# A change to a kernel

A Trainium2 kernel in Tile. Each change is traced through the code before it is run; then its result is given, and at the end why.

## The inputs

From the reference program:

~~~python
D_MODEL = 1024
BATCH = 1
SEQ = 256
DEPTH = 1
SSM_WIDTH = D_MODEL // 2
SSM_GROUP = 16
SSM_GROUPS = SSM_WIDTH // SSM_GROUP
SSM_STATE = 64
DT_MIN = 1e-3
DT_MAX = 1e-1
ATTN_HEADS = 8
HEAD_DIM = 64
ATTN_WIDTH = ATTN_HEADS * HEAD_DIM
MOBA_BLOCK = 256
MOBA_TOPK = 3
Q_CHUNK = 16
D_FF = 4 * D_MODEL
RMS_EPS = 1e-6
NEG_INF = -1e30
IN_COLS = SSM_WIDTH + 3 * ATTN_WIDTH + 2 * D_MODEL
kernel_name = "hybrid_s5_moba_gated_block"
_drawn_inputs = setup_inputs
def setup_inputs(seed: int = 0) -> dict:
    key = jax.random.key(seed)
    ks = jax.random.split(key, 24)
    f32 = jnp.float32
    def nrm(k, shape, scale):
        return jax.random.normal(k, shape, f32) * scale
    def gain(k):
        return 1.0 + 0.01 * jax.random.normal(k, (DEPTH, D_MODEL), f32)
    x = jax.random.normal(ks[0], (BATCH, SEQ, D_MODEL), f32)
    lam_re = -0.5 + 0.01 * jax.random.normal(ks[1], (DEPTH, SSM_GROUPS, SSM_STATE), f32)
    lam_im = (math.pi * jnp.arange(SSM_STATE, dtype=f32))[None, None, :] \
        + 0.01 * jax.random.normal(ks[2], (DEPTH, SSM_GROUPS, SSM_STATE), f32)
    log_dt = jax.random.uniform(ks[3], (DEPTH, SSM_GROUPS), f32,
                                minval=math.log(DT_MIN), maxval=math.log(DT_MAX))
    return {
        "x": x,
        "g_pre_mix": gain(ks[4]),
        "w_in": nrm(ks[5], (DEPTH, D_MODEL, IN_COLS), D_MODEL ** -0.5),
        "lam_re": lam_re,
        "lam_im": lam_im,
        "log_dt": log_dt,
        "b_re": nrm(ks[6], (DEPTH, SSM_GROUPS, SSM_STATE, SSM_GROUP), (2 * SSM_GROUP) ** -0.5),
        "b_im": nrm(ks[7], (DEPTH, SSM_GROUPS, SSM_STATE, SSM_GROUP), (2 * SSM_GROUP) ** -0.5),
        "c_re": nrm(ks[8], (DEPTH, SSM_GROUPS, SSM_GROUP, SSM_STATE), (2 * SSM_STATE) ** -0.5),
        "c_im": nrm(ks[9], (DEPTH, SSM_GROUPS, SSM_GROUP, SSM_STATE), (2 * SSM_STATE) ** -0.5),
        "d_skip": nrm(ks[10], (DEPTH, SSM_WIDTH), 1.0),
        "w_glu": nrm(ks[11], (DEPTH, SSM_WIDTH, SSM_WIDTH), SSM_WIDTH ** -0.5),
        "b_glu": nrm(ks[12], (DEPTH, SSM_WIDTH), 0.01),
        "w_branch_a": nrm(ks[13], (DEPTH, SSM_WIDTH, D_MODEL), SSM_WIDTH ** -0.5),
        "w_branch_b": nrm(ks[14], (DEPTH, ATTN_WIDTH, D_MODEL), ATTN_WIDTH ** -0.5),
        "w_out": nrm(ks[15], (DEPTH, D_MODEL, D_MODEL), D_MODEL ** -0.5),
        "g_post_mix": gain(ks[16]),
        "g_pre_ffn": gain(ks[17]),
        "w_ff1": nrm(ks[18], (DEPTH, D_MODEL, D_FF), D_MODEL ** -0.5),
        "w_ff2": nrm(ks[19], (DEPTH, D_FF, D_MODEL), D_FF ** -0.5),
        "g_post_ffn": gain(ks[20]),
    }
def setup_inputs(seed=0):
    import zlib
    import numpy as np
    out = dict(_drawn_inputs(seed))
    spreads = {}
    factors = {'g_pre_mix': 5.971,
     'lam_re': 200.0,
     'b_glu': 62.422,
     'g_post_mix': 200.0,
     'g_pre_ffn': 200.0,
     'g_post_ffn': 200.0,
     'lam_im': 35.56,
     'log_dt': 40.056,
     'b_re': 50.28,
     'b_im': 50.416,
     'c_re': 50.008,
     'c_im': 49.168}
    for name, (base, spread) in spreads.items():
        noise = np.random.default_rng([zlib.crc32(name.encode()), seed]).standard_normal(out[name].shape)
        drawn = base * np.exp(spread * noise) if base else spread * noise
        out[name] = __import__('jax').numpy.asarray(drawn.astype(out[name].dtype))
    for name, factor in factors.items():
        out[name] = (out[name] * factor).astype(out[name].dtype)
    return out
~~~

## The kernel

This version passes the check below.

~~~python
from contextlib import ExitStack
import numpy as np
import concourse.bass as bass
import concourse.tile as tile
from concourse import mybir
from concourse._compat import with_exitstack
F32 = mybir.dt.float32
F32R = mybir.dt.float32r
I32 = mybir.dt.int32
AF = mybir.ActivationFunctionType
ALU = mybir.AluOpType
AX = mybir.AxisListType
PSUM = bass.MemoryType.PSUM
P = 128
T = 256
D = 1024
KT = D // P
NI = 16
L = 4
NB = T // L
EPS = 1e-6
NEG = -1e30
MAGIC = 12582912.0
TWO_PI = 6.283185307179586
C1 = 6.28125
C2 = 0.0019350051879882812
C3 = 3.019916e-07
C23 = TWO_PI - C1
PI_IN = 3.1415925
NOSYNC = mybir.DependencyInfo(mybir.DependencyClass.NoSync, mybir.DependencyReason.DATA)
HALVES = ((slice(0, 64), slice(0, 16)), (slice(64, 128), slice(16, 32)))
def bcast(t, n):
    return t.unsqueeze(2).to_broadcast([P, t.shape[1], n])
def interleave(*gens):
    gens = list(gens)
    while gens:
        for g in list(gens):
            if next(g, "end") == "end":
                gens.remove(g)
def pair_b(t):
    return t.unsqueeze(1).to_broadcast([P, 2, T])
class Background:
    def __init__(self):
        self.tasks = []
        self.now = 0
    def add(self, gen):
        self.tasks.append([gen, 0])
    def run(self, budget):
        self.now += 1
        for t in list(self.tasks):
            first = True
            while (budget > 0 or first) and t[1] <= self.now:
                first = False
                c = next(t[0], None)
                if c is None:
                    self.tasks.remove(t)
                    break
                if isinstance(c, tuple):
                    t[1] = self.now + c[1]
                else:
                    budget -= c
    def done(self, gen):
        return all(t[0] is not gen for t in self.tasks)
    def finish(self, gen):
        for t in list(self.tasks):
            if t[0] is gen:
                for _ in gen:
                    pass
                self.tasks.remove(t)
@with_exitstack
def tile_hybrid_block(ctx, tc, a, out, taps=None):
    nc = tc.nc
    taps = taps or {}
    def after(later, earlier):
        tc.add_manual_dep(later.ins, earlier.ins.name, NOSYNC, reason="order")
    def tap(name, t):
        if name in taps:
            nc.sync.dma_start(out=taps[name], in_=t)
    const = ctx.enter_context(tc.tile_pool(name="const", bufs=1))
    wts = ctx.enter_context(tc.tile_pool(name="wts", bufs=1))
    small = ctx.enter_context(tc.tile_pool(name="small", bufs=2))
    ps_acc = ctx.enter_context(tc.tile_pool(name="ps_acc", bufs=4, space=PSUM))
    ps_aux = ctx.enter_context(tc.tile_pool(name="ps_aux", bufs=4, space=PSUM))
    def acc():
        t = ps_acc.tile([P, 2, T], F32, name="acc")
        return t
    def aux(shape=(P, 2, T)):
        t = ps_aux.tile(list(shape), F32, name="aux", tag="aux")
        return t
    W_IN = ("ssm", "k", "q", "v", "ga0", "ga1", "gb0", "gb1")
    srcs = {n: a["w_in"][c] for c, n in enumerate(W_IN)}
    srcs.update(glu=a["w_glu"], ba0=a["w_ba"][0], ba1=a["w_ba"][1], bb0=a["w_bb"][0], bb1=a["w_bb"][1],
                wo0=a["w_out"][0], wo1=a["w_out"][1])
    G = 8
    for g in range(G):
        srcs["ff1_%d" % g] = a["w_ff1"][g]
        srcs["ff2_%d" % g] = a["w_ff2"][g]
    order = list(W_IN) + ["bb0", "glu", "bb1", "ba0", "ba1", "wo0", "wo1", "ff1_0"]
    for g in range(1, G):
        order += ["ff1_%d" % g, "ff2_%d" % (g - 1)]
    order.append("ff2_%d" % (G - 1))
    pieces = []
    for n in order:
        flat = srcs[n].rearrange("p k n -> p (k n)")
        pieces += [flat[:, c:c + 1024] for c in range(0, flat.shape[1], 1024)]
    RAW, HL, BUDGET = 3, 5, 1.6
    raws, hls = [], []
    bg = Background()
    state = {"i": 0}
    def load(upto):
        while len(raws) < min(upto, len(pieces)):
            j = len(raws)
            raw = wts.tile([P, 1024], F32, name="w_raw", bufs=RAW)
            raws.append(raw)
            for c in ((0, 512), (512, 1024)) if j == 0 else ((0, 1024),):
                nc.sync.dma_start(out=raw[:, c[0]:c[1]], in_=pieces[j][:, c[0]:c[1]])
    def split_piece(upto):
        while len(hls) < min(upto, len(pieces)):
            j = len(hls)
            load(j + 1)
            hi, lo = hl_tiles()
            nc.scalar.activation(hi, raws[j], AF.Copy)
            nc.vector.tensor_sub(lo, raws[j], hi.bitcast(F32))
            load(j + 1 + RAW)
    def hl_tiles():
        hi = wts.tile([P, 1024], F32R, name="w_hi", bufs=HL)
        lo = wts.tile([P, 1024], F32R, name="w_lo", bufs=HL)
        hls.append((hi, lo))
        return hi, lo
    def split_half(j, h):
        hi, lo = hl_tiles() if h == 0 else hls[j]
        cs = slice(512 * h, 512 * h + 512)
        nc.scalar.activation(hi[:, cs], raws[j][:, cs], AF.Copy)
        nc.vector.tensor_sub(lo[:, cs], raws[j][:, cs], hi[:, cs].bitcast(F32))
    def piece(budget=BUDGET, ahead=3):
        i = state["i"]
        state["i"] += 1
        split_piece(i + 1 + ahead)
        bg.run(budget)
        return hls[i]
    def three(o, wh, wl, xh, xl, start, stop):
        nc.tensor.matmul(o, lhsT=wh, rhs=xh, start=start, stop=False)
        nc.tensor.matmul(o, lhsT=wh, rhs=xl, start=False, stop=False)
        nc.tensor.matmul(o, lhsT=wl, rhs=xh, start=False, stop=stop)
    def chunk(kts, xh, xl, get=acc, budget=BUDGET, tail=False):
        ps = [get(), get()]
        for kp in range(kts // 2):
            hi, lo = piece(budget)
            last = kp == kts // 2 - 1
            km = ([(k2, m) for m in range(4) for k2 in range(2)] if tail and last
                  else [(k2, m) for k2 in range(2) for m in range(4)])
            for k2, m in km:
                kt = 2 * kp + k2
                ws = slice(512 * k2 + P * m, 512 * k2 + P * m + P)
                three(ps[m // 2][:, m % 2, :], hi[:, ws], lo[:, ws], xh[:, kt, :], xl[:, kt, :],
                      start=(kt == 0 and m % 2 == 0), stop=(kt == kts - 1 and m % 2 == 1))
        return ps
    spar = const.tile([P, 3, NI], F32, name="spar")
    cols = const.tile([P, 36], F32, name="cols")
    shp = const.tile([P, 448], F32, name="shp")
    dsk = const.tile([32, NI, 32], F32, name="dsk")
    nc.scalar.dma_start(out=cols, in_=a["cols"])
    nc.scalar.dma_start(out=spar, in_=a["spar"])
    nc.gpsimd.dma_start(out=shp, in_=a["shp"])
    nc.gpsimd.dma_start(out=dsk, in_=a["dskip"])
    g_pre, g_post, g_pre_f, g_post_f = (cols[:, 8 * i:8 * i + 8] for i in range(4))
    b_glu = cols[:, 32:36]
    ident = shp[:, 0:128]
    mask = shp[:, 128:384]
    aidx = shp[:, 384:448]
    ones = const.tile([P, 2], F32, name="ones")
    nc.vector.memset(ones, 1.0)
    mhalf = const.tile([P, 2], F32, name="mhalf")
    nc.vector.memset(mhalf, -0.5)
    half_pi = const.tile([P, 1], F32, name="half_pi")
    nc.vector.memset(half_pi, 1.5707963267948966)
    warm = const.tile([P, 1], F32, name="warm")
    nc.scalar.activation(warm, half_pi, AF.Sin)
    def add_sums(ss, sq, first, last):
        for tt in range(2):
            nc.tensor.matmul(ss[:, tt:tt + 1], lhsT=sq[:, tt * P:(tt + 1) * P], rhs=ones[:, 0:1],
                             start=(first and tt == 0), stop=(last and tt == 1))
    def rstd_col(ss):
        ms = small.tile([P, 2], F32, name="ms")
        nc.vector.tensor_scalar(ms, ss, 1.0 / D, EPS, op0=ALU.mult, op1=ALU.add)
        rc = small.tile([P, 2], F32, name="rc", bufs=1)
        nc.gpsimd.tensor_tensor(rc, ms, mhalf, op=ALU.pow)
        return rc
    def rstd_rows(rc, get=None):
        pb = (get or aux)()
        for tt in range(2):
            nc.tensor.matmul(pb[:, 0, tt * P:(tt + 1) * P], lhsT=rc[:, tt:tt + 1].to_broadcast([P, P]),
                             rhs=ident, start=(tt == 0), stop=(tt == 1))
        return pb[:, 0, :]
    def split(hi, lo, src):
        nc.scalar.activation(hi, src, AF.Copy)
        nc.vector.tensor_sub(lo, src, hi.bitcast(F32))
    gates = ctx.enter_context(tc.tile_pool(name="gates", bufs=1))
    sg = [gates.tile([P, KT, T], F32, name="sg%d" % i) for i in range(2)]
    phase1 = ExitStack()
    qkv = phase1.enter_context(tc.tile_pool(name="qkv", bufs=1))
    qT = qkv.tile([P, 4, T], F32, name="qT")
    kT = qkv.tile([P, 4, T], F32, name="kT")
    v_tok = qkv.tile([P, 2, 512], F32, name="v_tok")
    u = qkv.tile([P, 4, L, NB], F32, name="u", tag="uv")
    xh = qkv.tile([P, KT, T], F32R, name="xh")
    xl = qkv.tile([P, KT, T], F32R, name="xl")
    att = Attention(nc, phase1.enter_context(tc.tile_pool(name="att", bufs=1)), mask, ident, aux)
    s5_pool = ExitStack()
    sp = s5_pool.enter_context(tc.tile_pool(name="s5", bufs=1))
    s5 = S5(nc, sp, aux, ident, aidx, half_pi, dsk, sg[1], tap)
    s5.load(a["bc"])
    xT = sp.tile([P, KT, T], F32, name="xT", tag="Tl")
    nc.sync.dma_start(out=xT[:, 0, :], in_=a["x"][:, 0, :])
    load(1)
    nc.sync.dma_start(out=xT[:, 1, :], in_=a["x"][:, 1, :])
    for j in range(1, 4):
        nc.sync.dma_start(out=xT[:, 2 * j:2 * j + 2, :], in_=a["x"][:, 2 * j:2 * j + 2, :])
        load(j + 1 if j < 3 else 3)
    xw = sp.tile([P, 2, 2, T], F32, name="xw", tag="tA")
    xsum = xw[:, 0]
    def x_tile(kt):
        nc.scalar.activation(xh[:, kt, :], xT[:, kt, :], AF.Copy, scale=g_pre[:, kt:kt + 1])
        nc.vector.scalar_tensor_tensor(xl[:, kt, :], in0=xT[:, kt, :], scalar=g_pre[:, kt:kt + 1],
                                       in1=xh[:, kt, :].bitcast(F32), op0=ALU.mult, op1=ALU.subtract)
    def x_square(j):
        sq = xw[:, 1] if j else xsum
        x2 = xT[:, 2 * j:2 * j + 2, :]
        nc.gpsimd.tensor_tensor(sq, x2, x2, op=ALU.mult)
        if j:
            nc.gpsimd.tensor_tensor(xsum, xsum, sq, op=ALU.add)
    x_tile(0)
    split_half(0, 0)
    x_tile(1)
    split_half(0, 1)
    for j in range(4):
        x_square(j)
        s5.zero(j)
        if 0 < j < 3:
            x_tile(2 * j)
            x_tile(2 * j + 1)
            split_piece(j + 1)
        if j == 1:
            s5.exp_dt(spar)
    s5.angles()
    x_tile(6)
    x_tile(7)
    def x_norm():
        yield "lag", 3
        ss = aux((P, 2))
        for m in range(2):
            add_sums(ss, xsum[:, m, :], first=(m == 0), last=(m == 1))
        state["rs_c"] = rstd_col(ss)
        yield 0.1
    rs_b = small.tile([P, T], F32, name="rs_b", tag="rs_b", bufs=1)
    xn_task = x_norm()
    bg.add(xn_task)
    yv = {}
    def s5_first():
        s5.sines()
        yield "lag", 2
        s5.powers()
        yield "lag", 1
        yield from s5.matrices(sp.tile([P, 2, NI, 32], F32, name="B0", tag="Tl"))
        yield from s5.rotation(0)
        yield from s5.rotation(1)
    first_task = s5_first()
    bg.add(first_task)
    ps = chunk(KT, xh, xl)
    bg.finish(xn_task)
    rs_c = state["rs_c"]
    nc.scalar.activation(rs_b, rstd_rows(rs_c), AF.Copy)
    for m in range(4):
        nc.vector.tensor_tensor(u[:, m].rearrange("p b a -> p a b"),
                                ps[m // 2][:, m % 2, :].rearrange("p (a b) -> p a b", b=L),
                                rs_b.rearrange("p (a b) -> p a b", b=L), op=ALU.mult)
    tap("u", u)
    def s5_rest():
        for q in range(4):
            for be in range(4):
                nc.sync.dma_start(out=s5.U4[32 * be:32 * be + 32, q::4, :],
                                  in_=u[32 * q:32 * q + 32, :, 3 - be, :])
                if be % 2 and q < 2:
                    yield "lag", 1
        while not bg.done(first_task):
            yield "lag", 1
        yield "lag", 3
        yield from s5.transposes()
        yield from s5.states(0)
        yield from s5.local()
        yield from s5.outputs(0)
        yield from s5.states(1)
        yield from s5.outputs(1)
        yield "lag", 2
        yv["v"] = v = qkv.tile([P, 4, L, NB], F32, name="v", tag="uv")
        for b in range(4):
            for q in range(4):
                nc.sync.dma_start(out=v[32 * q:32 * q + 32, :, b, :], in_=s5.y[32 * b:32 * b + 32, q::4, :])
            yield 1.0
    s5_task = s5_rest()
    bg.add(s5_task)
    def evac(dst, ps):
        for j in range(2):
            nc.vector.tensor_tensor(dst[:, 2 * j:2 * j + 2, :], ps[j], pair_b(rs_b), op=ALU.mult)
    evac(kT, chunk(KT, xh, xl))
    evac(qT, chunk(KT, xh, xl))
    att_task = att.run(qT, kT, v_tok)
    bg.add(att_task)
    pv = [acc(), acc()]
    pvf = [t.rearrange("p a b -> p (a b)") for t in pv]
    for kp in range(4):
        hi, lo = piece()
        for k2 in range(2):
            kt = 2 * kp + k2
            ws = slice(512 * k2, 512 * k2 + 512)
            for tt in range(2):
                ts = slice(tt * P, tt * P + P)
                nc.tensor.matmul(pvf[tt], lhsT=xh[:, kt, ts], rhs=hi[:, ws], start=(kt == 0), stop=False)
                nc.tensor.matmul(pvf[tt], lhsT=xh[:, kt, ts], rhs=lo[:, ws], start=False, stop=False)
                nc.tensor.matmul(pvf[tt], lhsT=xl[:, kt, ts], rhs=hi[:, ws], start=False, stop=(kt == KT - 1))
    for tt in range(2):
        nc.scalar.activation(v_tok[:, tt, :], pvf[tt], AF.Copy, scale=rs_c[:, tt:tt + 1])
    def gate(g, c):
        ps = chunk(KT, xh, xl)
        for j in range(2):
            s = sg[g][:, 4 * c + 2 * j:4 * c + 2 * j + 2, :]
            nc.vector.tensor_tensor(s, ps[j], pair_b(rs_b), op=ALU.mult)
    def sigmoid(g, c):
        for j in range(2):
            s = sg[g][:, 4 * c + 2 * j:4 * c + 2 * j + 2, :]
            nc.scalar.activation(s, s, AF.Sigmoid)
    for g in range(2):
        for c in range(2):
            gate(g, c)
    bg.finish(s5_task)
    bg.finish(att_task)
    s5_pool.close()
    yb_h, yb_l = att.yb_h, att.yb_l
    v = yv["v"]
    tap("vT", v)
    mid = phase1.enter_context(tc.tile_pool(name="mid", bufs=1))
    v_h = mid.tile([P, 4, T], F32R, name="v_h")
    v_l = mid.tile([P, 4, T], F32R, name="v_l")
    ya_h = mid.tile([P, 4, T], F32R, name="ya_h")
    ya_l = mid.tile([P, 4, T], F32R, name="ya_l")
    mg_h = mid.tile([P, KT, T], F32R, name="mg_h")
    mg_l = mid.tile([P, KT, T], F32R, name="mg_l")
    vf = v.rearrange("p m b a -> p m (b a)")
    for j in range(2):
        js = slice(2 * j, 2 * j + 2)
        split(v_h[:, js, :], v_l[:, js, :], vf[:, js, :])
    def branch_b(c):
        pb = chunk(4, yb_h, yb_l)
        for j in range(2):
            s = sg[1][:, 4 * c + 2 * j:4 * c + 2 * j + 2, :]
            nc.vector.tensor_tensor(s, pb[j], s, op=ALU.mult)
    sigmoid(1, 0)
    branch_b(0)
    sigmoid(1, 1)
    ps = chunk(4, v_h, v_l)
    sigmoid(0, 0)
    sigmoid(0, 1)
    for m in range(4):
        sgl = mid.tile([P, L, NB], F32, name="sgl", bufs=2)
        nc.scalar.activation(sgl.rearrange("p b a -> p (b a)"), ps[m // 2][:, m % 2, :], AF.Sigmoid,
                             bias=b_glu[:, m:m + 1])
        nc.vector.tensor_tensor(sgl, sgl, v[:, m], op=ALU.mult)
        split(ya_h[:, m, :].rearrange("p (a b) -> p b a", b=L),
              ya_l[:, m, :].rearrange("p (a b) -> p b a", b=L), sgl)
    branch_b(1)
    for c in range(2):
        pa = chunk(4, ya_h, ya_l)
        for j in range(2):
            ms = slice(4 * c + 2 * j, 4 * c + 2 * j + 2)
            nc.vector.tensor_tensor(sg[0][:, ms, :], pa[j], sg[0][:, ms, :], op=ALU.mult)
            nc.vector.tensor_tensor(sg[0][:, ms, :], sg[0][:, ms, :], sg[1][:, ms, :], op=ALU.add)
            split(mg_h[:, ms, :], mg_l[:, ms, :], sg[0][:, ms, :])
    mix, xres = sg[1], sg[0]
    nc.sync.dma_start(out=xres, in_=a["x"])
    msum = small.tile([P, T], F32, name="msum", bufs=1)
    def square_sums(ss, m, src, dst, g):
        sq = small.tile([P, T], F32, name="sq1", bufs=3)
        nc.scalar.activation(sq, src, AF.Square)
        if dst is not None:
            nc.scalar.activation(dst, src, AF.Copy, scale=g[:, m:m + 1])
        if m == 0:
            nc.gpsimd.tensor_copy(msum, sq)
        elif m < 6:
            nc.gpsimd.tensor_tensor(msum, msum, sq, op=ALU.add)
        else:
            if m == 6:
                add_sums(ss, msum, first=True, last=False)
            add_sums(ss, sq, first=False, last=(m == 7))
    ss = None
    for c in range(2):
        ps = chunk(KT, mg_h, mg_l, tail=(c == 1))
        if c == 1:
            ss = aux((P, 2))
        for m in range(4):
            square_sums(ss, 4 * c + m, ps[m // 2][:, m % 2, :], mix[:, 4 * c + m, :], g_post)
    rm = rstd_rows(rstd_col(ss))
    phase1.close()
    ffn = ctx.enter_context(tc.tile_pool(name="ffn", bufs=1))
    hf = ffn.tile([P, KT, T], F32, name="hf")
    h_h = ffn.tile([P, KT, T], F32R, name="h_h")
    h_l = ffn.tile([P, KT, T], F32R, name="h_l")
    def residual(m):
        nc.vector.tensor_tensor(mix[:, m, :], mix[:, m, :], rm, op=ALU.mult)
        eng = nc.gpsimd if m else nc.vector
        eng.tensor_tensor(hf[:, m, :], mix[:, m, :], xres[:, m, :], op=ALU.add)
    def weigh(m):
        nc.scalar.activation(h_h[:, m, :], hf[:, m, :], AF.Copy, scale=g_pre_f[:, m:m + 1])
        nc.vector.scalar_tensor_tensor(h_l[:, m, :], in0=hf[:, m, :], scalar=g_pre_f[:, m:m + 1],
                                       in1=h_h[:, m, :].bitcast(F32), op0=ALU.mult, op1=ALU.subtract)
    for m in range(3):
        residual(m)
    for m in range(KT):
        weigh(m)
        if m + 3 < KT:
            residual(m + 3)
    rh_b = small.tile([P, T], F32, name="rh_b", tag="rs_b", bufs=1)
    def ff_norm():
        ss = acc()[:, 0, 0:2]
        for m in range(6):
            square_sums(ss, m, hf[:, m, :], None, None)
        yield "lag", 2
        for m in (6, 7):
            square_sums(ss, m, hf[:, m, :], None, None)
        yield "lag", 1
        rc = rstd_col(ss)
        yield "lag", 1
        nc.scalar.activation(rh_b, rstd_rows(rc, acc), AF.Copy)
    def ff1(g):
        return chunk(KT, h_h, h_l, get=aux)
    def hidden(ps):
        f_h = ffn.tile([P, 4, T], F32R, name="f_h", bufs=2)
        f_l = ffn.tile([P, 4, T], F32R, name="f_l", bufs=2)
        for j in range(2):
            js = slice(2 * j, 2 * j + 2)
            r = ffn.tile([P, 2, T], F32, name="r", bufs=2)
            nc.vector.scalar_tensor_tensor(r, in0=ps[j], scalar=0.0, in1=pair_b(rh_b),
                                           op0=ALU.max, op1=ALU.mult)
            nc.scalar.activation(f_h[:, js, :], r, AF.Square)
            nc.gpsimd.tensor_tensor(r, r, r, op=ALU.mult)
            nc.vector.tensor_sub(f_l[:, js, :], r, f_h[:, js, :].bitcast(F32))
        return f_h, f_l
    def ff2(g, f_h, f_l):
        last = g == G - 1
        ws = [piece() for _ in range(4)] if last else None
        for k, m in ([(k, m) for m in range(8) for k in range(4)] if last
                     else [(k, m) for k in range(4) for m in range(8)]):
            if not last and m == 0:
                hi, lo = piece()
            elif last:
                hi, lo = ws[k]
            s = slice(P * m, P * m + P)
            three(po[m // 2][:, m % 2, :], hi[:, s], lo[:, s], f_h[:, k, :], f_l[:, k, :],
                  start=(g == 0 and k == 0 and m % 2 == 0), stop=(last and k == 3 and m % 2 == 1))
    norm_task = ff_norm()
    ps = ff1(0)
    bg.add(norm_task)
    ps1 = ff1(1)
    bg.finish(norm_task)
    po = [acc() for _ in range(4)]
    f = hidden(ps)
    for g in range(1, G):
        if g > 1:
            ps1 = ff1(g)
        ff2(g - 1, *f)
        f = hidden(ps1)
    ff2(G - 1, *f)
    fg = sg[0]
    ss = aux((P, 2))
    for m in range(KT):
        square_sums(ss, m, po[m // 2][:, m % 2, :], fg[:, m, :], g_post_f)
    rf = rstd_rows(rstd_col(ss))
    for m in range(KT):
        nc.vector.tensor_tensor(fg[:, m, :], fg[:, m, :], rf, op=ALU.mult)
        eng = nc.gpsimd if m % 2 else nc.vector
        eng.tensor_tensor(fg[:, m, :], fg[:, m, :], hf[:, m, :], op=ALU.add)
        if m % 2:
            nc.sync.dma_start(out=out[:, m - 1:m + 1, :], in_=fg[:, m - 1:m + 1, :])
class S5:
    def __init__(self, nc, sp, aux, ident, aidx, half_pi, dsk, spare, tap):
        self.nc, self.sp, self.aux, self.ident, self.aidx, self.tap = nc, sp, aux, ident, aidx, tap
        self.half_pi, self.dsk, self.spare, self.E = half_pi, dsk, spare, {}
        self.U4 = sp.tile([P, NI, NB], F32, name="U4")
        self.bc = sp.tile([P, 4, NI, 16], F32, name="bc", tag="bcy")
        self.B4 = [sp.tile([P, NI, 4, 32], F32, name="B4%d" % j) for j in range(2)]
        self.CA = [sp.tile([P, NI, 5, 32], F32, name="CA%d" % j) for j in range(2)]
        self.cnt = 0
    def zero(self, part):
        self.nc.gpsimd.memset((self.B4 + self.CA)[part], 0.0)
    def load(self, bc):
        self.nc.gpsimd.dma_start(out=self.bc, in_=bc)
    def sm(self, dt=F32):
        self.cnt += 1
        t = self.sp.tile([P, NI], dt, name="sm%d" % self.cnt)
        return t
    def ts(self, o, i, s1, s2, o0, o1):
        self.nc.vector.tensor_scalar(o, i, s1, s2, op0=o0, op1=o1)
    def tt(self, o, x, y, op, eng=None):
        (eng or self.nc.vector).tensor_tensor(o, x, y, op=op)
    def stt(self, o, x, c, y, o0, o1):
        self.nc.vector.scalar_tensor_tensor(o, in0=x, scalar=c, in1=y, op0=o0, op1=o1)
    def exp(self, o, x):
        sm, ts, tt, stt = self.sm, self.ts, self.tt, self.stt
        xc, n, r, p, h, s1, s2 = sm(), sm(), sm(), sm(), sm(), sm(I32), sm(I32)
        yield ts(xc, x, -104.0, 89.0, ALU.max, ALU.min)
        yield ts(n, xc, 1.4426950408889634, MAGIC, ALU.mult, ALU.add)
        yield ts(n, n, MAGIC, None, ALU.subtract, ALU.bypass)
        yield stt(r, n, -0.693359375, xc, ALU.mult, ALU.add)
        yield ts(h, n, 0.5, MAGIC, ALU.mult, ALU.add)
        yield stt(r, n, 2.12194440e-4, r, ALU.mult, ALU.add)
        yield ts(h, h, MAGIC, None, ALU.subtract, ALU.bypass)
        yield ts(p, r, 1.0 / 5040, None, ALU.mult, ALU.bypass)
        yield tt(n, n, h, ALU.subtract)
        yield stt(p, p, 1.0 / 720, r, ALU.add, ALU.mult)
        yield ts(s1, h, 127.0, 8388608.0, ALU.add, ALU.mult)
        yield stt(p, p, 1.0 / 120, r, ALU.add, ALU.mult)
        yield ts(s2, n, 127.0, 8388608.0, ALU.add, ALU.mult)
        for c in (1.0 / 24, 1.0 / 6, 0.5, 1.0):
            yield stt(p, p, c, r, ALU.add, ALU.mult)
        yield stt(o, p, 1.0, s1.bitcast(F32), ALU.add, ALU.mult)
        yield tt(o, o, s2.bitcast(F32), ALU.mult)
    def exp_dt(self, spar):
        self.lr, self.li, ldt = spar[:, 0, :], spar[:, 1, :], spar[:, 2, :]
        self.den, t0 = self.sm(), self.sm()
        self.dt = self.sm()
        def den():
            yield self.tt(self.den, self.lr, self.lr, ALU.mult)
            yield self.tt(t0, self.li, self.li, ALU.mult)
            yield self.tt(self.den, self.den, t0, ALU.add)
            yield self.nc.vector.reciprocal(self.den, self.den)
        interleave(self.exp(self.dt, ldt), den())
    def angles(self):
        sm, ts, tt, stt = self.sm, self.ts, self.tt, self.stt
        x, th, k, self.ph, self.mag = sm(), sm(), sm(), sm(), sm()
        psi, kk, self.hi, self.lo, self.r4 = sm(), sm(), sm(), sm(), sm()
        ph, hi = self.ph, self.hi
        def reduce():
            yield ts(k, th, 1.0 / TWO_PI, MAGIC, ALU.mult, ALU.add)
            yield ts(k, k, MAGIC, None, ALU.subtract, ALU.bypass)
            yield stt(ph, k, -C1, th, ALU.mult, ALU.add)
            yield stt(ph, k, -C2, ph, ALU.mult, ALU.add)
            yield stt(ph, k, -C3, ph, ALU.mult, ALU.add)
            yield ts(ph, ph, PI_IN, -PI_IN, ALU.min, ALU.max)
            yield ts(kk, ph, 4.0 / TWO_PI, MAGIC, ALU.mult, ALU.add)
            yield ts(kk, kk, MAGIC, None, ALU.subtract, ALU.bypass)
            yield ts(psi, ph, 4.0, None, ALU.mult, ALU.bypass)
            yield stt(psi, kk, -C1, psi, ALU.mult, ALU.add)
            yield stt(psi, kk, -C23, psi, ALU.mult, ALU.add)
            yield ts(hi, psi, 12288.0, None, ALU.add, ALU.bypass)
            yield ts(hi, hi, 12288.0, None, ALU.subtract, ALU.bypass)
            yield tt(self.lo, psi, hi, ALU.subtract)
        tt(th, self.li, self.dt, ALU.mult)
        tt(x, self.lr, self.dt, ALU.mult)
        interleave(reduce(), self.exp(self.mag, x))
        tt(self.r4, self.mag, self.mag, ALU.mult)
        tt(self.r4, self.r4, self.r4, ALU.mult)
    def sines(self):
        nc, sm = self.nc, self.sm
        self.sh, self.ch, ab = sm(), sm(), sm()
        nc.scalar.activation(self.sh, self.ph, AF.Sin, scale=0.5)
        nc.scalar.activation(ab, self.ph, AF.Abs)
        nc.scalar.activation(self.ch, ab, AF.Sin, scale=-0.5, bias=self.half_pi)
    def powers(self):
        sm, ts, tt, stt = self.sm, self.ts, self.tt, self.stt
        self.are = are = self.sp.tile([P, 5, NI], F32, name="are")
        self.aim = aim = self.sp.tile([P, 5, NI], F32, name="aim")
        cs, sn = sm(), sm()
        nr, t0, t1, cre, cim = sm(), sm(), sm(), sm(), sm()
        lr, li, den = self.lr, self.li, self.den
        stt(cs, self.sh, -2.0, self.sh, ALU.mult, ALU.mult)
        stt(sn, self.sh, 2.0, self.ch, ALU.mult, ALU.mult)
        stt(are[:, 1], cs, 1.0, self.mag, ALU.add, ALU.mult)
        tt(aim[:, 1], self.mag, sn, ALU.mult)
        def coef():
            yield ts(nr, are[:, 1], -1.0, None, ALU.add, ALU.bypass)
            yield tt(t1, aim[:, 1], li, ALU.mult)
            yield tt(cre, nr, lr, ALU.mult)
            yield tt(cim, aim[:, 1], lr, ALU.mult)
            yield tt(cre, cre, t1, ALU.add)
            yield tt(t0, nr, li, ALU.mult)
            yield tt(cre, cre, den, ALU.mult)
            yield tt(cim, cim, t0, ALU.subtract)
            yield tt(cim, cim, den, ALU.mult)
        def power(d):
            x0, x1 = d // 2, d - d // 2
            t2, t3, t4, t5 = sm(), sm(), sm(), sm()
            yield tt(t2, are[:, x0], are[:, x1], ALU.mult)
            yield tt(t3, aim[:, x0], aim[:, x1], ALU.mult)
            yield tt(t4, are[:, x0], aim[:, x1], ALU.mult)
            yield tt(t5, aim[:, x0], are[:, x1], ALU.mult)
            yield tt(are[:, d], t2, t3, ALU.subtract)
            yield tt(aim[:, d], t4, t5, ALU.add)
        interleave(coef(), power(2))
        interleave(power(3), power(4))
        self.cre, self.cim = cre, cim
    def matrices(self, B0):
        nc, sp, tt = self.nc, self.sp, self.tt
        G = nc.gpsimd
        are, aim, cre, cim, B4, CA = self.are, self.aim, self.cre, self.cim, self.B4, self.CA
        br, bi, cr, ci = (self.bc[:, j] for j in range(4))
        V = nc.vector
        w1 = sp.tile([P, 4, NI, 16], F32, name="w1", tag="tC")
        w2 = self.spare[:, 0:2, :].rearrange("p s (i c) -> p s i c", c=16)
        bbr, bbi = w1[:, 0], w1[:, 1]
        tmp = {G: (w1[:, 2], w1[:, 3]), V: (w2[:, 0], w2[:, 1])}
        def combine(eng, o, x, ax, y, ay, op, swap=False):
            p0, p1 = tmp[eng]
            tt(p0, x, bcast(ax, 16), ALU.mult, eng)
            tt(p1, y, bcast(ay, 16), ALU.mult, eng)
            if swap:
                p0, p1 = p1, p0
            if len(o) == 1:
                tt(o[0], p0, p1, op, eng)
            else:
                for d, (pp, cc) in zip(o, HALVES):
                    tt(d, p0[pp], p1[pp], op, eng)
        def halves(t, be):
            return [t[pp, :, be, cc] for pp, cc in HALVES]
        nci = ci
        nc.scalar.activation(nci, ci, AF.Copy, scale=-1.0)
        combine(G, [bbr], br, cre, bi, cim, ALU.subtract)
        combine(V, [bbi], bi, cre, br, cim, ALU.add)
        for j, src in ((0, cr), (1, nci)):
            for d, (pp, cc) in zip(halves(CA[j], 0), HALVES):
                nc.scalar.activation(d, src[pp], AF.Copy)
        yield 1.0
        self.B0 = [B0[:, j] for j in range(2)]
        for j, src in ((0, bbr), (1, bbi)):
            for d, (pp, cc) in zip(halves(B4[j], 0), HALVES):
                nc.scalar.activation(d, src[pp], AF.Copy)
            nc.scalar.activation(self.B0[j], B4[j][:, :, 0, :], AF.Copy)
        for be in (1, 2, 3):
            combine(G, halves(B4[0], be), bbr, are[:, be], bbi, aim[:, be], ALU.subtract)
            combine(V, halves(B4[1], be), bbi, are[:, be], bbr, aim[:, be], ALU.add)
            yield 1.4
        for d in (1, 2, 3, 4):
            combine(G, halves(CA[0], d), cr, are[:, d], nci, aim[:, d], ALU.add)
            combine(V, halves(CA[1], d), cr, aim[:, d], nci, are[:, d], ALU.subtract, swap=True)
            yield 1.4
    def transposes(self):
        nc, B4 = self.nc, self.B4
        self.y = self.sp.tile([P, NI, NB], F32, name="y", tag="bcy")
        self.B4T = B4T = [t.rearrange("p i b c -> p i (b c)") for t in B4]
        for i4 in range(4):
            for j in range(2):
                tp = self.aux((P, 4, P))
                for i in range(4):
                    nc.tensor.transpose(tp[:, i, :], B4T[j][:, 4 * i4 + i, :], self.ident)
                nc.scalar.activation(B4T[j][:, 4 * i4:4 * i4 + 4, :], tp, AF.Copy)
            yield 0.6
        self.tap("B4T0", B4T[0])
    def local(self):
        nc, CA = self.nc, self.CA
        pt = self.aux((P, 4, P))
        for ct in range(4):
            for j in range(3):
                for q in range(4):
                    ii = 4 * ct + q
                    o = pt[32 * q:32 * q + 32, ct, :]
                    if j < 2:
                        nc.tensor.matmul(o, lhsT=self.B0[j][:, ii, :],
                                         rhs=CA[j][:, ii, 0:4, :].rearrange("p d c -> p (d c)"),
                                         start=(ct == 0 and j == 0), stop=False)
                    else:
                        nc.tensor.matmul(o[:, 0:32], lhsT=self.ident[0:32, 0:32], rhs=self.dsk[:, ii, :],
                                         start=False, stop=(ct == 3))
        self.Tl = Tl = self.sp.tile([P, NI, 4, 32], F32, name="Tl", tag="Tl")
        tm = self.spare[:, 0:2, :].rearrange("p s (t n) -> p (s t) n", n=P)
        nc.gpsimd.memset(Tl, 0.0)
        nc.scalar.activation(tm, pt, AF.Copy)
        yield "lag", 1
        pt4 = tm.rearrange("p t (d c) -> p t d c", c=32)
        for q in range(4):
            for be in range(4):
                nc.gpsimd.tensor_copy(Tl[32 * be:32 * be + 32, q::4, 3 - be:4, :],
                                      pt4[32 * q:32 * q + 32, :, 0:1 + be, :])
            yield 0.5
    def rotation(self, hf):
        nc, sp, ts = self.nc, self.sp, self.ts
        V, G = nc.vector, nc.gpsimd
        H = NI // 2
        hi, lo, r4 = (t[:, hf * H:hf * H + H] for t in (self.hi, self.lo, self.r4))
        ab3 = self.aidx.unsqueeze(1).to_broadcast([P, H, NB])
        if hf:
            Er, Ei, R = (self.spare[:, 2 * j:2 * j + 2, :].rearrange("p s (h a) -> p (s h) a", a=NB)
                         for j in (1, 2, 3))
        else:
            Er, Ei, R = (sp.tile([P, H, NB], F32, name=n) for n in ("Er", "Ei", "R"))
        self.E[hf] = Er, Ei, R
        wA = sp.tile([P, 2, H, NB], F32, name="wA", tag="tA")
        wB = sp.tile([P, 2, H, NB], F32, name="wB", tag="tB")
        ang, rnd, alo = wA[:, 0], wA[:, 1], wB[:, 0]
        V.tensor_tensor(alo, ab3, bcast(lo, NB), op=ALU.mult)
        V.tensor_tensor(ang, ab3, bcast(hi, NB), op=ALU.mult)
        yield 1.2
        V.tensor_tensor(rnd, ang, alo, op=ALU.add)
        ts(rnd, rnd, 1.0 / TWO_PI, MAGIC, ALU.mult, ALU.add)
        ts(rnd, rnd, MAGIC, None, ALU.subtract, ALU.bypass)
        yield 1.2
        V.scalar_tensor_tensor(ang, in0=rnd, scalar=-C1, in1=ang, op0=ALU.mult, op1=ALU.add)
        V.scalar_tensor_tensor(ang, in0=rnd, scalar=-C23, in1=ang, op0=ALU.mult, op1=ALU.add)
        yield 1.2
        V.tensor_tensor(ang, ang, alo, op=ALU.add)
        ts(ang, ang, PI_IN, -PI_IN, ALU.min, ALU.max)
        V.memset(R[:, :, 0:1], 0.0)
        V.tensor_copy(R[:, :, 1:], bcast(r4, NB - 1))
        yield "lag", 1
        nc.scalar.activation(Ei, ang, AF.Sin)
        nc.scalar.activation(ang, ang, AF.Abs)
        nc.scalar.activation(Er, ang, AF.Sin, scale=-1.0, bias=self.half_pi)
        yield 0.1
    def states(self, hf):
        nc, sp, aux, U4 = self.nc, self.sp, self.aux, self.U4
        V = nc.vector
        G = nc.gpsimd if hf else nc.vector
        H = NI // 2
        S = [aux((P, H, NB)), aux((P, H, NB))]
        for j in range(2):
            for i in range(H):
                nc.tensor.matmul(S[j][:, i, :], lhsT=self.B4T[j][:, hf * H + i, :], rhs=U4[:, hf * H + i, :],
                                 start=(i == 0), stop=(i == H - 1))
        yield "lag", 1
        er, ei, R = self.E[hf]
        wt, pt, zt = (sp.tile([P, 2, H, NB], F32, name="wpz" + n, tag="t" + n) for n in "ABC")
        w, p, z = ([t[:, j] for j in range(2)] for t in (wt, pt, zt))
        V.tensor_tensor(w[0], S[0], er, op=ALU.mult)
        V.tensor_tensor(p[0], S[1], ei, op=ALU.mult)
        G.tensor_tensor(w[0], w[0], p[0], op=ALU.add)
        yield 1.2 if hf else 1.8
        V.tensor_tensor(w[1], S[1], er, op=ALU.mult)
        V.tensor_tensor(p[1], S[0], ei, op=ALU.mult)
        G.tensor_tensor(w[1], w[1], p[1], op=ALU.subtract)
        yield ("lag", 1) if hf else 1.8
        for j in range(2):
            V.tensor_tensor_scan(z[j].rearrange("p i a -> p (i a)"), R.rearrange("p i a -> p (i a)"),
                                 w[j].rearrange("p i a -> p (i a)"), 0.0, op0=ALU.mult, op1=ALU.add)
        yield 1.3
        self.X = X = [sp.tile([P, H, NB + 1], F32, name="X%d" % j) for j in range(2)]
        for j in range(2):
            V.memset(X[j][:, :, 0:1], 0.0)
        V.tensor_tensor(w[0], z[0], er, op=ALU.mult)
        V.tensor_tensor(p[0], z[1], ei, op=ALU.mult)
        G.tensor_tensor(X[0][:, :, 1:], w[0], p[0], op=ALU.subtract)
        yield 1.2 if hf else 1.8
        V.tensor_tensor(w[1], z[1], er, op=ALU.mult)
        V.tensor_tensor(p[1], z[0], ei, op=ALU.mult)
        G.tensor_tensor(X[1][:, :, 1:], w[1], p[1], op=ALU.add)
        yield ("lag", 2) if hf else 1.8
        self.tap("X%d" % hf, X[0])
    def outputs(self, hf):
        nc, CA, U4 = self.nc, self.CA, self.U4
        H = NI // 2
        py = self.aux((P, H, NB))
        for i in range(H):
            ii = hf * H + i
            nc.tensor.matmul(py[:, i, :], lhsT=self.Tl[:, ii].rearrange("p b c -> p (b c)"), rhs=U4[:, ii, :],
                             start=(i == 0), stop=False)
        for i in range(H):
            ii = hf * H + i
            for j in range(2):
                nc.tensor.matmul(py[:, i, :], lhsT=CA[j][:, ii, 1:5, :].rearrange("p d c -> p (d c)"),
                                 rhs=self.X[j][:, i, 0:NB], start=False, stop=(i == H - 1 and j == 1))
        nc.scalar.activation(self.y[:, hf * H:hf * H + H, :], py, AF.Gelu_apprx_tanh)
        yield 0.3
class Attention:
    def __init__(self, nc, pool, mask, ident, aux):
        self.nc, self.pool, self.aux, self.ident = nc, pool, aux, ident
        self.mask = (mask[:, P:2 * P], mask)
        self.prob = [pool.tile([P, 4, n], F32, name="prob%d" % i) for i, n in enumerate((P, T))]
        self.pT0 = pool.tile([P, 4, T], F32, name="pT0")
        self.pT1 = pool.tile([P, 4, P], F32, name="pT1")
        self.mx = [pool.tile([P, 4], F32, name="mx%d" % i) for i in range(2)]
        self.sm = [pool.tile([P, 4], F32, name="sm%d" % i) for i in range(2)]
        self.yb_h = pool.tile([P, 4, T], F32R, name="yb_h")
        self.yb_l = pool.tile([P, 4, T], F32R, name="yb_l")
    def scores(self, g, qt):
        nc, n = self.nc, (P, T)[qt]
        sc = [self.aux((P, 2, n)), self.aux((P, 2, n))]
        for e in range(2):
            for par in range(2):
                rows = slice(64 * par, 64 * par + 64)
                nc.tensor.matmul(sc[par][:, e, :], lhsT=self.qT[rows, 2 * g + e, qt * P:qt * P + P],
                                 rhs=self.kT[rows, 2 * g + e, 0:n], start=(e == 0), stop=(e == 1))
        return sc
    def mask_max(self, qt, sc):
        for h in range(4):
            self.nc.vector.tensor_tensor_reduce(
                out=self.prob[qt][:, h, :], in0=sc[h % 2][:, h // 2, :], in1=self.mask[qt], scale=-0.125,
                scalar=3e38, op0=ALU.add, op1=ALU.min, accum_out=self.mx[qt][:, h:h + 1])
    def exp(self, qt):
        for h in range(4):
            p = self.prob[qt][:, h, :]
            self.nc.scalar.activation(p, p, AF.Exp, scale=-1.0, bias=self.mx[qt][:, h:h + 1],
                                      accum_out=self.sm[qt][:, h:h + 1])
    def norm(self, qt):
        self.nc.vector.reciprocal(self.sm[qt], self.sm[qt])
        for h in range(4):
            p = self.prob[qt][:, h, :]
            self.nc.scalar.activation(p, p, AF.Copy, scale=self.sm[qt][:, h:h + 1])
    def transposes(self):
        nc, (p0, p1) = self.nc, self.prob
        for f in range(2):
            tp = self.aux((P, 2, T))
            for e in range(2):
                h = 2 * f + e
                nc.tensor.transpose(tp[:, e, 0:P], p0[:, h, :], self.ident)
                nc.tensor.transpose(tp[:, e, P:T], p1[:, h, 0:P], self.ident)
            nc.scalar.activation(self.pT0[:, 2 * f:2 * f + 2, :], tp, AF.Copy)
        tp = self.aux((P, 4, P))
        for h in range(4):
            nc.tensor.transpose(tp[:, h, :], p1[:, h, P:T], self.ident)
        nc.scalar.activation(self.pT1, tp, AF.Copy)
    def values(self, g, v_tok):
        nc = self.nc
        yp = self.aux((P, 2, T))
        for e in range(2):
            for kt, pT, qs in ((0, self.pT0, slice(0, T)), (1, self.pT1, slice(P, T))):
                for par in range(2):
                    h = 2 * e + par
                    hc = slice(64 * (4 * g + h), 64 * (4 * g + h) + 64)
                    nc.tensor.matmul(yp[64 * par:64 * par + 64, e, qs], lhsT=v_tok[:, kt, hc], rhs=pT[:, h, :],
                                     start=(e == 0 and kt == 0), stop=(e == 1 and kt == 1))
        gs = slice(2 * g, 2 * g + 2)
        nc.scalar.activation(self.yb_h[:, gs, :], yp, AF.Copy)
        nc.vector.tensor_sub(self.yb_l[:, gs, :], yp, self.yb_h[:, gs, :].bitcast(F32))
    def run(self, qT, kT, v_tok):
        self.qT, self.kT = qT, kT
        yield "lag", 1
        for g in range(2):
            sc = self.scores(g, 0)
            yield "lag", 1
            self.mask_max(0, sc)
            if g:
                self.values(g - 1, v_tok)
            sc = self.scores(g, 1)
            yield "lag", 1
            self.exp(0)
            self.mask_max(1, sc)
            yield "lag", 1
            self.norm(0)
            self.exp(1)
            yield "lag", 1
            self.norm(1)
            yield "lag", 1
            self.transposes()
        yield "lag", 1
        self.values(1, v_tok)
def _layout(i):
    f = {k: np.asarray(v)[0] for k, v in i.items()}
    def kxn(w, n):
        k, c = w.shape
        return np.ascontiguousarray(w.reshape(k // P, P, c // n, n).transpose(2, 1, 0, 3))
    def col(v):
        return v.reshape(-1, P).T
    def states(b):
        return b.reshape(NI, P, *b.shape[2:]).swapaxes(0, 1)
    w_in = kxn(f["w_in"], 512)[[0, 2, 1, 3, 4, 5, 6, 7]]
    ldt = np.repeat(f["log_dt"][:, None], 64, axis=1)
    spar = np.stack([states(f["lam_re"]), states(f["lam_im"]), states(ldt)], axis=1)
    bc = np.stack([states(f["b_re"]), states(f["b_im"]),
                   states(f["c_re"].swapaxes(1, 2)), states(f["c_im"].swapaxes(1, 2))], axis=1)
    dskip = np.zeros((32, NI, 32), np.float32)
    for c in range(32):
        dskip[c, :, c] = f["d_skip"].reshape(NI, 32)[:, c]
    shp = np.zeros((P, 448), np.float32)
    shp[:, 0:128] = np.eye(P)
    shp[:, 256:384] = np.where(np.arange(P)[None, :] <= np.arange(P)[:, None], 0.0, NEG)
    shp[:, 384:448] = np.arange(NB)[None, :]
    return {
        "x": np.ascontiguousarray(f["x"].T.reshape(KT, P, T).swapaxes(0, 1)),
        "cols": np.ascontiguousarray(np.concatenate(
            [col(f[k]) for k in ("g_pre_mix", "g_post_mix", "g_pre_ffn", "g_post_ffn", "b_glu")], axis=1)),
        "shp": shp,
        "spar": np.ascontiguousarray(spar),
        "bc": np.ascontiguousarray(bc),
        "dskip": dskip,
        "w_in": w_in,
        "w_glu": kxn(f["w_glu"], 512)[0],
        "w_ba": kxn(f["w_branch_a"], 512),
        "w_bb": kxn(f["w_branch_b"], 512),
        "w_out": kxn(f["w_out"], 512),
        "w_ff1": kxn(f["w_ff1"], 512),
        "w_ff2": np.ascontiguousarray(f["w_ff2"].reshape(8, 4, P, D).swapaxes(1, 2)),
    }
def kernel(**inputs):
    import concourse.bacc as _bacc
    from concourse.bass_utils import run_bass_kernel_spmd as _run
    arrays = {"in_%s_dram" % k: v for k, v in _layout(inputs).items()}
    nc = _bacc.Bacc("TRN2", target_bir_lowering=False, num_devices=1)
    aps = {k[3:-5]: nc.dram_tensor(k, v.shape, mybir.dt.from_np(v.dtype), kind="ExternalInput").ap()
           for k, v in arrays.items()}
    out = nc.dram_tensor("out_0_dram", (P, KT, T), F32, kind="ExternalOutput").ap()
    with tile.TileContext(nc) as tc:
        tile_hybrid_block(tc, aps, out)
    r = _run(nc, [arrays], core_ids=[0])
    got = np.asarray(r.results[0]["out_0_dram"])
    return np.ascontiguousarray(got.swapaxes(0, 1).reshape(D, T).T)[None]
~~~

## The check

Each version is built for the chip and then run in the instruction-level simulator with its race detector on. The run must end, and the outputs must be finite and agree with the reference within bounds. A version can fail by a data race, a semaphore race, a deadlock, NaN or inf, wrong values, a read of memory that it has not written, or a refusal by the build. The simulator fills memory that was never written with NaN and refuses most reads of bytes that still belong to an earlier tile. Tile gives a tile its slot at its first write; tiles of one tag take their slots in the order in which the code first writes them, while other ready work may be reordered; a deadlock over slots is found when the kernel is built. The race detector takes semaphore waits and drains, with what follows from them, as order. Queue order serves between TensorE's matmuls and transposes, except in the row-tile case below; on another engine it does not order a compute instruction's write after an earlier compute instruction's read, whatever the distance. It also counts as data races, when nothing orders them, two engines on one PSUM bank and 32-partition quadrant, reads included; two matmuls from different row tiles of one tiling mode into one bank and quadrant; and two Pool instructions in which different Q7 cores both read or both write the same 16 partitions, the cores being counted from each operand's start partition. A wait on an engine's compute instruction covers its earlier compute instructions. Most reads of SBUF or PSUM bytes last written under another tensor's name are refused, padding included.

## Change 1, to the kernel above

~~~diff
--- before.py
+++ after.py
@@ -103,7 +103,7 @@
     for n in order:
         flat = srcs[n].rearrange("p k n -> p (k n)")
         pieces += [flat[:, c:c + 1024] for c in range(0, flat.shape[1], 1024)]
-    RAW, HL, BUDGET = 3, 5, 1.6
+    RAW, HL, BUDGET = 3, 5, 3.2
     raws, hls = [], []
     bg = Background()
     state = {"i": 0}
~~~

### Trace

1. The diff has one hunk. `BUDGET` goes from 1.6 to 3.2; it is the default of `piece` and `chunk` and reaches only `bg.run(budget)`. No shape, tag, bank or index changes. What changes is the point in code order where background generators emit their work.

2. Which tasks can move? A numeric yield does `budget -= c`. A lag yield sets `t[1] = self.now + c[1]` and stops the task whatever the budget. In `Attention.run` and `ff_norm` every yield is a lag, and `first` guarantees one step per run, so both keep their places. `values(0)` still follows the write of `v_tok`. Only `s5_first` and `s5_rest` move, apart from the tail of `x_norm`, which has no work left.

3. First trips, runs 1 to 4 (ssm chunk). Run 1: `x_norm` lags to 4; `sines` is emitted and lags to 3. Run 3: `powers`, lag to 4. Run 4: `x_norm` comes first in the list, emits `add_sums` on `xsum`, sets `state["rs_c"]`, costs 0.1 and ends. `s5_first` then has 3.1 and emits the first matrices part (1.0), be=1 and be=2, leaving -0.7. B0 takes tag "Tl" after xT; the last xT readers, `x_tile(7)` and `x_square(3)`, are earlier in the code. Does `wA` (tag "tA") overtake the reads of `xw`? Rotation comes later than run 4, so it does not.

4. Runs 5 to 12. Run 5: be=3, d=1, d=2. Run 6: d=3, d=4 and rotation(0)'s first part. Run 7: two more parts, then lag. Run 8: the sines of rotation(0) and three parts of rotation(1). Run 9: the fourth part, lag. Run 10: done. `s5_rest` emits its U4 copies in runs 5 to 8; u was written before `bg.add(s5_task)`. In run 10 `bg.done(first_task)` holds and `yield "lag", 3` sets 13.

5. Middle and last trips. Run 13: four transpose parts at 0.6, then states(0) matmuls, lag. Run 14: both w halves (1.8 each, ending at -0.4). Run 15: scan, X0, X1. Run 16: `local` up to its lag. Run 17: four copy steps, outputs(0), states(1) matmuls. Run 18: w. Run 19: scan and X, lag 2. Run 21: outputs(1), lag 2. Runs 23 and 24: the v copies.

6. Is `spare` = sg[1] still free when used? rotation(1) puts E[1] in sg[1][:, 2:8], last read in run 19, and `tm` in sg[1][:, 0:2], last read in run 17. `gate(1, 0)` uses runs 25 to 28 and writes `sg[1]` after them. gate(0, c) writes only sg[0]. The earlier schedule widens this margin.

7. Can the four aux slots lock? Attention holds two score tiles over a run, S5 two S tiles. Run 14: S (2) is read in code before `scores` (2) is emitted. Run 16: `pt` joins two scores and is evacuated in the same step by `nc.scalar.activation(tm, pt, AF.Copy)`. Run 17: run 16's `mask_max(1, sc)` has already read the scores; `py` is evacuated by the Gelu, then S takes two. Run 19: S was last read in run 18, before attention emits its three tp tiles, each evacuated, and two scores. Every wait for a slot is met by a reader earlier in code, so no cycle forms.

8. One-slot tags. In "tA" after `xw`, and in "tB" and "tC", the users run one after another inside the two generators, and `s5_rest` waits for `first_task`. X0/X1 of states(0) are read in outputs(0) before states(1) rewrites them. "bcy": bc is last read in `matrices`, y first written in outputs(0). "uv": u is last read in run 8, v first written in run 23. "Tl": B0 is read by `local`'s matmuls, then `memset(Tl, 0.0)` follows.

9. Do Pool neighbours or the weight ring change? Attention issues no Pool work, and between the `pow` of `x_norm` in run 4 and `square_sums` Pool work is S5's own, in unchanged generator order. The ring still splits before `bg.run`: piece i+3 reuses the slot of piece i-2, whose matmuls are already emitted. Semaphores come from Tile and follow the new trace.

10. Weighing: only positions move, and each producer remains ahead of its reader. The riskiest access is rotation(1)'s early write into sg[1] with its reads in states(1); `for g in range(2): for c in range(2): gate(g, c)` closes it by overwriting only from run 28. The forecast is a pass.

Verdict before the run: it passes the check (chance of passing: 92 in 100).

### Result

The version passed the check.

## Why change 1 passed

A near version produced NaN or inf:

~~~text
NonfiniteError: wpzC_1751 has 14048 nonfinite elements, 21.435546875%
~~~

From that version to this one:

~~~diff
--- before.py
+++ after.py
@@ -104,5 +104,5 @@
         flat = srcs[n].rearrange("p k n -> p (k n)")
         pieces += [flat[:, c:c + 1024] for c in range(0, flat.shape[1], 1024)]
-    RAW, HL, BUDGET = 3, 5, 0.8
+    RAW, HL, BUDGET = 3, 5, 3.2
     raws, hls = [], []
     bg = Background()
~~~

The easiest break is the loan of `sg[1]` to the S5 work. `rotation(1)` puts Er, Ei and R in `self.spare[:, 2 * j:2 * j + 2, :]`, that is `sg[1][:, 2:8]`, and `states(1)` reads them. The gates later write `sg[1]`; Tile orders accesses as the code emits them, so only the pace keeps the loan. The code decides this.

At 3.2, states(1) ends in run 19 and `tm` is last read in run 17; `gate(1, 0)` writes only after run 28, `gate(1, 1)` after run 32.

At 0.8, recounted, `rotation(1)` ends in run 20, transposes take runs 23 and 24, states(0) runs 25 to 30, `local` starts in run 31 and has two of its four copy steps left after run 32. `bg.finish(s5_task)` emits these, outputs(0) and states(1) after both gates. R, `sg[1][:, 6:8]`, then holds gate values, and `tensor_tensor_scan` multiplies its carry by them; overflow is the likely route to the message. `wpzC` is the scan's output tile z, and the percentage makes it 14048 of 65536 elements, the size of one half, `z[j]`. `local` in run 31 would also overwrite gate output with `tm`.

`BUDGET` = 3.2 finishes the borrower before the owner returns; 1.6 did so too, as it passed.

On a chip. No chip run of this version is shown, and a pass in the simulator leaves that open.

The trace in hindsight. Step 6 decided it: E[1] last read in run 19, `sg[1]` overwritten from run 28. It reached the right cause.

Step 2 counts the tail of `x_norm` among what moves; at 1.6 its 0.1 leaves 1.5, so it ends in run 4 there too. Step 4 is false in "U4 copies in runs 5 to 8": the four lags fall in runs 5 to 8, and the copies for q = 2 and 3 come in run 9. Step 8 repeats this in "u is last read in run 8"; it is run 9, still before run 23. Step 5 is false in "Runs 23 and 24: the v copies": four steps of 1.0 against 3.2 all fit in run 23, and run 24 only ends the generator.

The pass settles the aux slots of step 7 and the order of step 8.

To carry over. When a change alters the pace of background work that borrows another tensor's memory, count the run of its last read against the run in which the owner first writes; the build and Tile's ordering do not protect a value overwritten in code order.
